# A change to a kernel

A Trainium2 kernel in Tile. Each change is traced through the code before it is run; then its result is given, and at the end why.

## The inputs

From the reference program:

~~~python
D_MODEL = 2048
BATCH = 1
SEQ = 256
DEPTH = 1
CHUNK = 64
MIX_W = D_MODEL // 2
N_BRANCH = 3
LRU_W = MIX_W
LRU_BLOCKS = 16
LRU_BW = LRU_W // LRU_BLOCKS
CONV_W = 4
LRU_C = 8.0
ATT_HEADS = 8
ATT_HD = MIX_W // ATT_HEADS
ATT_LEFT_CHUNKS = 8
ATT_BAND = (ATT_LEFT_CHUNKS + 1) * CHUNK
MAX_REL = 128
N_REL = 2 * MAX_REL + 1
SSM_W = MIX_W
SSM_GROUP = 16
SSM_G = SSM_W // SSM_GROUP
SSM_P = 64
FFN_HIDDEN = -(-8 * D_MODEL // (3 * 256)) * 256
IN_SPLITS = [LRU_W, LRU_W, MIX_W, MIX_W, MIX_W, SSM_W]
IN_W = sum(IN_SPLITS) + N_BRANCH * D_MODEL
NORM_EPS = 1e-6
MASK_VALUE = -1e30
kernel_name = "hybrid_gated_lru_chunkattn_s5_encoder"
~~~

The reference program's inputs, by name, type and shape:

~~~text
x: float32 [1, 256, 2048]
norm_mix_g: float32 [1, 2048]
w_in: float32 [1, 2048, 12288]
gate_bias: float32 [1, 3, 2048]
lru_conv_w: float32 [1, 4, 1024]
lru_conv_b: float32 [1, 1024]
lru_wa: float32 [1, 16, 64, 64]
lru_ba: float32 [1, 1024]
lru_wx: float32 [1, 16, 64, 64]
lru_bx: float32 [1, 1024]
lru_lambda: float32 [1, 1024]
attn_rel_bias: float32 [1, 8, 257]
ssm_a_re: float32 [1, 64, 64]
ssm_a_im: float32 [1, 64, 64]
ssm_b_re: float32 [1, 64, 64, 16]
ssm_b_im: float32 [1, 64, 64, 16]
ssm_c_re: float32 [1, 64, 16, 64]
ssm_c_im: float32 [1, 64, 16, 64]
ssm_d: float32 [1, 1024]
ssm_log_step: float32 [1, 64]
ssm_w_glu: float32 [1, 1024, 2048]
w_branch: float32 [1, 3, 1024, 2048]
w_out: float32 [1, 2048, 2048]
norm_ffn_g: float32 [1, 2048]
w_ffn_gate: float32 [1, 2048, 5632]
w_ffn_up: float32 [1, 2048, 5632]
w_ffn_down: float32 [1, 5632, 2048]
norm_final_g: float32 [2048]
~~~

## The kernel

This version passes the check below. Parts that the changes do not touch are left out, as marked.

~~~python
import math
from contextlib import ExitStack
import numpy as np
import concourse.bass as bass
import concourse.tile as tile
from concourse import mybir
from concourse._compat import with_exitstack
F32 = mybir.dt.float32
F32R = mybir.dt.float32r
BF16 = mybir.dt.bfloat16
I32 = mybir.dt.int32
AF = mybir.ActivationFunctionType
ALU = mybir.AluOpType
AX = mybir.AxisListType
P = 128
S = 256
D = 2048
KT = D // P
MW = 1024
HID = 5632
NH = 8
EPS = 1e-6
MASK = -1e30
UK = 2
RAWB = 4
LEAD = 5
PARTB = 3
AHEAD = 2
WARM = 9
NORM_STEP = 13
ROOM = 0.4
LO_WEIGHT = 1.22
ROOM_ACT = 1.5
W_AP = 0.2
W_MIN = 0.15
MAGIC = 12582912.0
LOG2E = 1.4426950408889634
LN2_HI = 0.693359375
LN2_LO = -2.12194440e-4
TWO_PI = 2.0 * math.pi
# ... lines 41 to 43 left out
SIN_S = 6.283185005187988
RB_EXT = 384
C_ID = 0
C_IOTA = 128
C_BM = 384
C_CM = 386
C_HPI = 390
C_TINY = 391
C_N = 392
R_G1, R_G2, R_CW, R_CB, R_BA, R_BX, R_LAM, R_D, R_S5 = 0, 16, 32, 64, 72, 80, 88, 96, 104
R_N = 200
class Meter:
    def __init__(self, eng, load, key, weigh):
        self._eng, self._load, self._key, self._weigh = eng, load, key, weigh
    def __getattr__(self, name):
        fn = getattr(self._eng, name)
        def call(*args, **kw):
            self._load[self._key] += self._weigh(name, args, kw)
            return fn(*args, **kw)
        return call
def _free(ap):
    n = 1
    for s in ap.shape[1:]:
        n *= s
    return n
def _weigh_vec(name, args, kw):
    n = _free(args[0]) / 960.0
    per = {"tensor_scalar": 0.55, "tensor_copy": 0.8, "memset": 0.55, "tensor_tensor_scan": 2.0}.get(name, 1.0)
    if name in ("tensor_scalar", "scalar_tensor_tensor") and not isinstance(args[2], float):
        return W_AP + n
    return W_MIN + per * n
def _weigh_act():
    tables = {AF.Exp: {0}, AF.Tanh: {0, 11}, AF.Gelu_apprx_tanh: {11}, AF.Sin: {9}, AF.Sqrt: {3}}
    now = [3]
    def weigh(name, args, kw):
        if name == "dma_start":
            return 0.05
        w = 0.2 + _free(args[0]) / 1200.0
        if name == "activation":
            need = tables.get(args[2])
            if need and now[0] not in need:
                now[0] = min(need)
                w += 0.3
            if "accum_out" in kw:
                w += 0.1
        return w
    return weigh
def _weigh_pe(name, args, kw):
    n = _free(args[0])
    return 0.109 if name == "transpose" else (0.2267 if n == 512 else 0.0009 * n + 0.02)
@with_exitstack
def trunk(
# ... lines 96 to 98 left out
):
    nc = tc.nc
    ctx.enter_context(tc.manual_schedule())
    state = {"done": 0}
    load = {"vec": 0.0, "act": 0.0, "pe": 0.0}
    vec = Meter(nc.vector, load, "vec", _weigh_vec)
    act = Meter(nc.scalar, load, "act", _weigh_act())
    pe = Meter(nc.tensor, load, "pe", _weigh_pe)
    pool = nc.gpsimd
    x, out, w_in, w_glu, w_out = x[0], out[0], w_in[0], ssm_w_glu[0], w_out[0]
    w_gate, w_up, w_down = w_ffn_gate[0], w_ffn_up[0], w_ffn_down[0]
    const = ctx.enter_context(tc.tile_pool(name="const", bufs=1))
    wp = ctx.enter_context(tc.tile_pool(name="wp", bufs=3))
    big = ctx.enter_context(tc.tile_pool(name="big", bufs=1))
    tp = ctx.enter_context(tc.tile_pool(name="tp", bufs=2))
    pm = ctx.enter_context(tc.tile_pool(name="pm", bufs=4, space=bass.MemoryType.PSUM))
    ps = ctx.enter_context(tc.tile_pool(name="ps", bufs=2, space=bass.MemoryType.PSUM))
    taken = {"sm": -9}
    def sm(name):
        taken["sm"] = state["done"]
        return ps.tile([P, 512], F32, tag="sm", name=name, bufs=2)
    def sm_free():
        while state["done"] < taken["sm"] + 1:
            yield None
    xa = big.tile([P, 2, D], F32, tag="A", name="xa")
    xf = big.tile([P, KT, S], F32, tag="B", name="xf")
    cst = const.tile([P, C_N], F32, name="cst")
    prm = const.tile([P, R_N], F32, name="prm")
    warm = tp.tile([P, 512], BF16, tag="t", name="warm")
    wsc = const.tile([P, 1], F32, name="wsc")
    pool.memset(warm, 0.0)
    pool.memset(wsc, 1.0)
    wps = sm("warm_ps")
    for _ in range(WARM):
        pe.matmul(wps, warm[:, :P], warm, start=True, stop=True)
    ident = cst[:, C_ID:C_ID + P]
    iota = cst[:, C_IOTA:C_IOTA + S]
    g1 = prm[:, R_G1:R_G1 + KT]
    def split(dst_hi, dst_lo, src, scale=None):
        if scale is None:
            act.copy(dst_hi, src)
            vec.tensor_sub(dst_lo, src, dst_hi.bitcast(F32))
        else:
            act.activation(dst_hi, src, AF.Identity, scale=scale)
            vec.scalar_tensor_tensor(dst_lo, src, scale, dst_hi.bitcast(F32), ALU.mult, ALU.subtract)
    def rstd_of(dst, ss, scr):
        v, t = scr[:, 0:2], scr[:, 2:4]
        vec.tensor_scalar(v, ss, 1.0 / D, EPS, ALU.mult, ALU.add)
        act.activation(t, v, AF.Sqrt)
        vec.reciprocal(dst, t)
        vec.tensor_mul(t, dst, dst)
        vec.tensor_mul(t, t, v)
        vec.tensor_scalar(t, t, -0.5, 1.5, ALU.mult, ALU.add)
        vec.tensor_mul(dst, dst, t)
    def expacc(dst, src, tmp):
        xc, kf, r = (tmp[:, i] for i in range(3))
        ki = tmp[:, 3].bitcast(I32)
        vec.tensor_scalar(xc, src, -104.0, 89.0, ALU.max, ALU.min)
        vec.tensor_scalar(kf, xc, LOG2E, MAGIC, ALU.mult, ALU.add)
        vec.tensor_scalar(kf, kf, MAGIC, None, ALU.subtract)
        vec.scalar_tensor_tensor(r, kf, -LN2_HI, xc, ALU.mult, ALU.add)
        vec.scalar_tensor_tensor(r, kf, -LN2_LO, r, ALU.mult, ALU.add)
        vec.tensor_scalar(ki, kf, 127.0, 0.0, ALU.add, ALU.max)
        vec.tensor_scalar(ki, ki, 23, None, ALU.logical_shift_left)
        yield 0
        vec.tensor_scalar(xc, r, 1.0 / 5040, None, ALU.mult)
        for c in (720, 120, 24, 6, 2, 1):
            vec.scalar_tensor_tensor(xc, xc, 1.0 / c, r, ALU.add, ALU.mult)
        vec.tensor_scalar(xc, xc, 1.0, None, ALU.add)
        vec.tensor_mul(dst, xc, ki.bitcast(F32))
        yield 0
    steps = []
    raws, his, los = {}, {}, {}
    on_load, on_step, place = {}, {}, {}
    late, late_pe = {}, {}
    def later(n, fn):
        late.setdefault(state["done"] + n, []).append(fn)
    def later_pe(n, fn):
        late_pe.setdefault(state["done"] + n, []).append(fn)
    def add_job(src, kt, c0, body, pre=None):
        for k0 in range(0, kt, UK):
            steps.append((src, k0, c0, body, kt, pre if k0 == 0 else None))
    def load_unit(i):
        if i >= len(steps):
            return
        if i in on_load:
            on_load[i]()
        src, k0, c0 = steps[i][:3]
        raw = wp.tile([P, UK, 512], F32, tag="raw", name="raw", bufs=RAWB)
        raws[i] = raw
        if i > 1:
            nc.sync.dma_start(
                raw, src[k0 * P:(k0 + UK) * P, c0:c0 + 512].rearrange("(k p) n -> p k n", p=P))
        else:
            for kk in range(UK):
                if i == 0:
                    nc.sync.dma_start(xf[:, kk, :], x_fm[:, kk, :])
                nc.sync.dma_start(raw[:, kk, :], src[(k0 + kk) * P:(k0 + kk + 1) * P, c0:c0 + 512])
    def hi_part(i, kk=slice(None)):
        if i >= len(steps):
            return
        if i not in his:
            if i in place:
                his[i], los[i] = place[i]()
            else:
                his[i] = wp.tile([P, UK, 512], F32R, tag="hi", name="hi", bufs=PARTB)
                los[i] = wp.tile([P, UK, 512], F32R, tag="lo", name="lo", bufs=PARTB)
        act.copy(his[i][:, kk, :], raws[i][:, kk, :])
    def lo_part(i, kk=slice(None)):
        if i < len(steps):
            vec.tensor_sub(los[i][:, kk, :], raws[i][:, kk, :], his[i][:, kk, :].bitcast(F32))
    def as_body(get_x, evac):
        acc = {}
        def body(i, k0, kt):
            xh, xl = get_x()
            if k0 == 0:
                for h in range(2):
                    acc[h] = pm.tile([P, 512], F32, tag="mm", name="mm")
            hi, lo = his.pop(i), los.pop(i)
            raws.pop(i)
            for kk in range(UK):
                k = k0 + kk
                for h in range(2):
                    hs = slice(h * P, (h + 1) * P)
                    pe.matmul(acc[h], xh[:, k, hs], hi[:, kk, :], start=k == 0, stop=False)
                    pe.matmul(acc[h], xl[:, k, hs], hi[:, kk, :], start=False, stop=False)
                    pe.matmul(acc[h], xh[:, k, hs], lo[:, kk, :], start=False, stop=k == kt - 1)
            if k0 + UK == kt:
                evac(dict(acc))
        return body
    xth = big.tile([P, KT, S], F32R, tag="TH", name="xth")
    xtl = big.tile([P, KT, S], F32R, tag="TL", name="xtl")
    def transpose_tokens(src, kt0, name):
        t = sm(name)
        for i in range(2):
            for h in range(2):
                pe.transpose(t[:, i * S + h * P:i * S + (h + 1) * P], src(h, kt0 + i), ident)
        return t
    def load_x(c):
        if c > 0:
            nc.sync.dma_start(xf[:, 2 * c:2 * c + 2, :], x_fm[:, 2 * c:2 * c + 2, :])
    def load_xa(i):
        h, q = divmod(i, 2)
        nc.sync.dma_start(xa[:, h, q * MW:(q + 1) * MW], x[h * P:(h + 1) * P, q * MW:(q + 1) * MW])
    def prep_x(c):
        for k in (2 * c, 2 * c + 1):
            split(xth[:, k, :], xtl[:, k, :], xf[:, k, :], g1[:, k:k + 1])
    mix = ctx.enter_context(ExitStack())
    mx = mix.enter_context(tc.tile_pool(name="mx", bufs=1))
    ss = const.tile([P, 2], F32, name="ss")
    scr = const.tile([P, 4], F32, name="scr")
    rstd = const.tile([P, 2], F32, name="rstd")
    ssx = const.tile([P, 2, 2], F32, name="ssx")
    def x_square(i):
        h, q = divmod(i, 2)
        junk = mx.tile([P, MW], F32, tag="bd", name="junk")
        act.activation(junk, xa[:, h, q * MW:(q + 1) * MW], AF.Square, accum_out=ssx[:, h, q:q + 1])
        if i == 3:
            vec.tensor_reduce(ss, ssx, AX.X, ALU.add)
            rstd_of(rstd, ss, scr)
    u = mx.tile([P, NH, S], F32, name="u")
    yt = {}
    O_LX, O_LG, O_Q, O_K, O_V, O_U, O_G = 0, 1024, 2048, 3072, 4096, 5120, 6144
    ready = set()
    def proj_job(off, evac, pre=None):
        def when_normed(acc):
            later(max(1, NORM_STEP + 1 - state["done"]), lambda: evac(acc))
        add_job(w_in, KT, off, as_body(lambda: (xth, xtl), when_normed), pre)
    def fm_evac(name, dst):
        def evac(acc):
            t = tp.tile([P, 2, 512], F32, tag="t", name="tm")
            for h in range(2):
                act.activation(t[:, h, :], acc[h], AF.Identity, scale=rstd[:, h:h + 1])
            def turn():
                for m in (0, 2):
                    tt = transpose_tokens(lambda h, k: t[:, h, k * P:(k + 1) * P], m, "fm_ps")
                    later(1, lambda m=m, tt=tt: act.copy(dst(m), tt.rearrange("p (k s) -> p k s", k=2)))
                later(2, lambda: ready.add(name))
            later_pe(1, turn)
        return evac
    for hf in range(2):
        proj_job(O_U + hf * 512, fm_evac(f"u{hf}", lambda m, hf=hf: u[:, 4 * hf + m:4 * hf + m + 2, :]))
    lru = {}
    def lru_dst(hf, i):
        def dst(m):
            if (hf, i) not in lru:
                lru[hf, i] = mx.tile([P, 4, S + 3], F32, tag="m4", name=("xp", "gt")[i], bufs=5)
                if i == 0:
                    pool.memset(lru[hf, i][:, :, 0:3], 0.0)
            t = lru[hf, i]
            return t[:, m:m + 2, 3:] if i == 0 else t[:, m:m + 2, :S]
        return dst
# ... lines 291 to 295 left out
    def gate_jobs(br):
        def bias():
            if br == 0:
                merged[0] = big.tile([P, 2, D], F32, tag="B", name="merged")
                gb[br] = merged[0]
            else:
                gb[br] = big.tile([P, 2, D], F32, tag="A", name=f"gb{br}")
            act.dma_start(gb[br][:, 0, :], gate_bias[0, br].partition_broadcast(P))
        def pre():
            later_pe(3, bias)
        for n in range(4):
            cs = slice(n * 512, (n + 1) * 512)
            def evac(acc, cs=cs):
                g = gb[br]
                for h in (1, 0):
                    vec.scalar_tensor_tensor(g[:, h, cs], acc[h], rstd[:, h:h + 1], g[:, 0, cs], ALU.mult, ALU.add)
                def squash():
                    for h in range(2):
                        act.activation(g[:, h, cs], g[:, h, cs], AF.Tanh, scale=0.5)
                later(1, squash)
            proj_job(O_G + br * D + n * 512, evac, pre if n == 0 else None)
    def branch_jobs(br, need):
        for n in range(4):
# ... lines 319 to 322 left out
            if br == 2:
                def evac_glu(acc, tg=tg):
                    def do():
                        t = tp.tile([P, 2, 512], F32, tag="t", name="tg")
                        for h in range(2):
                            act.activation(t[:, h, :], acc[h], AF.Tanh, scale=0.5)
                        tg[0] = t
                    later(1, do)
                add_job(w_glu, NH, n * 512, as_body(get, evac_glu), pre)
                pre = None
            def evac(acc, n=n, cs=cs, tg=tg):
                def do():
                    g, m = gb[br], merged[0]
# ... lines 336 to 353 left out
    def merged_transposes(n):
        if n == 0:
            mt[0] = (big.tile([P, KT, S], F32R, tag="TH", name="mth"), big.tile([P, KT, S], F32R, tag="TL", name="mtl"))
        mh, ml = mt[0]
        for k0 in (4 * n, 4 * n + 2):
            t = transpose_tokens(lambda h, k: merged[0][:, h, k * P:(k + 1) * P], k0, "mt_ps")
            v = t.rearrange("p (k s) -> p k s", k=2)
            later(1, lambda k0=k0, v=v: split(mh[:, k0:k0 + 2, :], ml[:, k0:k0 + 2, :], v))
# ... lines 362 to 364 left out
    def qkv_dst(nm, hf):
        def dst(m):
            if (nm, hf) not in qkv:
                qkv[nm, hf] = mx.tile([P, 4, S], F32, tag="m4", name=nm, bufs=5)
            return qkv[nm, hf][:, m:m + 2, :]
        return dst
    for hf in range(2):
        for nm, off in (("q", O_Q), ("k", O_K)):
            proj_job(off + hf * 512, fm_evac(f"{nm}{hf}", qkv_dst(nm, hf)))
        def evac_v(acc, hf=hf):
            qkv["v", hf] = mx.tile([P, 2, 512], F32, tag="m4", name="v", bufs=5)
            for h in range(2):
                act.activation(qkv["v", hf][:, h, :], acc[h], AF.Identity, scale=rstd[:, h:h + 1])
            later(1, lambda: ready.add(f"v{hf}"))
# ... lines 379 to 383 left out
    def gen_lru():
        lam = prm[:, R_LAM:R_LAM + 8]
        lp = const.tile([P, 9, 8], F32, name="lp")
        ab, e, s, s2, pl, sp2, sp4n, hba, hbx = (lp[:, i, :] for i in range(9))
        vec.scalar_tensor_tensor(ab, lam, -1.0, lam, ALU.mult, ALU.min)
        yield from expacc(e, ab, const.tile([P, 4, 8], F32, name="ea"))
# ... lines 390 to 406 left out
        lt = big.tile([P, 4, 4, S], F32, tag="A", name="lt")
        for hf in range(2):
            bd = mx.tile([P, 2, 4, P], F32, tag="bd", name="bd")
# ... lines 410 to 414 left out
            xc = mx.tile([P, 4, S + 3], F32, tag="m4", name="xc", bufs=5)[:, :, :S]
# ... lines 416 to 421 left out
            for m in range(4):
                j = 4 * hf + m
                def col(r):
                    return prm[:, r + j:r + j + 1]
                for c in range(1, 4):
# ... lines 427 to 475 left out
            if hf == 0:
                while "s5prep" not in ready:
                    yield None
                yt[0] = tuple(mx.tile([P, NH, S], F32R, tag=f"y{i}", name=f"ya{i}") for i in range(2))
# ... lines 480 to 483 left out
    def gen_att():
        while "q0" not in ready:
            yield None
        rbs = mx.tile([NH, RB_EXT], F32, tag="pt", name="rbs", bufs=2)
# ... lines 488 to 494 left out
        first = True
        for hf in range(2):
            bt = mx.tile([P, 2, 4, P], F32, tag="bd", name="bt")
# ... lines 498 to 504 left out
            if first:
                yt[1] = tuple(mx.tile([P, NH, S], F32R, tag=f"y{i}", name=f"yb{i}") for i in range(2))
                first = False
            q, k, v = (qkv[n, hf] for n in "qkv")
            for pr in range(2):
                s = mx.tile([P, 2, 384], F32, tag="s", name="s")
                st = mx.tile([P, 3, 2, 2], F32, tag="st", name="st", bufs=2)
# ... lines 512 to 553 left out
                for i in range(2):
                    pt = mx.tile([P, 384], F32, tag="pt", name="pt", bufs=2)
# ... lines 556 to 576 left out
    sbc, sbu = (tc.dram_tile([2, NH, P, S], F32R, name=f"s5_{n}") for n in "bu")
    def to_scratch(dst, b0, src):
        st = mx.tile([P, 2, 2, S], F32R, tag="T2", name="stage")
        act.copy(st[:, 0], src)
        yield 0
        vec.tensor_sub(st[:, 1], src, st[:, 0].bitcast(F32))
        yield 1
        for i in range(2):
            pool.dma_start(dst[i, b0:b0 + 2].rearrange("b p s -> p b s"), st[:, i])
        yield 1
    def load_bc(b):
        bc = mx.tile([P, 2, 4, S], F32R, tag="bc", name="bc")
        for i, src, order in ((0, sbc, (0, 0, 1)), (1, sbu, (0, 1, 0))):
            for k, part in enumerate(order):
                pool.dma_start(bc[32 * k:32 * k + 32, i], src[part, b].rearrange("(j p) s -> p j s", p=32))
        return bc
    def gen_s5():
        ci = mx.tile([P, 2, 32, 16], F32, tag="y0", name="s5ci")
        bt = mx.tile([P, NH, S], F32, tag="y1", name="s5bt")
        act.dma_start(ci, ssm_c)
        act.dma_start(bt, ssm_b)
        sp = mx.tile([P, 11, 32], F32, name="s5par")
# ... lines 599 to 601 left out
        tmp = mx.tile([P, 4, 32], F32, tag="T1", name="eb", bufs=2)
# ... lines 603 to 617 left out
        act.activation(w0, f, AF.Sin, scale=SIN_S)
# ... lines 619 to 638 left out
        tmp = mx.tile([P, 2, 32, 16], F32, tag="bc", name="s5ct")
        co = mx.tile([P, 2, 32, 16], F32, name="s5co")
# ... lines 641 to 668 left out
        for b in range(NH):
            ct = mx.tile([P, 2, 4, 2, 16], F32, tag="ct", name="ct")
# ... lines 671 to 675 left out
            for sb in range(2):
# ... lines 677 to 683 left out
                t1 = mx.tile([P, 2, 512], F32, tag="T1", name="t1", bufs=2)
                t2 = mx.tile([P, 2, 512], F32, tag="T2", name="t2")
# ... lines 686 to 716 left out
    def gen_tab():
# ... lines 718 to 720 left out
        for s in range(16):
            while s5["tab"] < s - 1:
                yield None
            cs_ = mx.tile([P, 2, S], F32, tag="cs", name="cs", bufs=2)
            q = mx.tile([P, 2, S], F32, tag="sn", name="sn", bufs=2)
            mg = mx.tile([P, 2, S], F32, tag="mg", name="mg", bufs=2)
# ... lines 727 to 739 left out
    def gen_bu():
        bc = s5["load"]
        for s in range(16):
# ... lines 743 to 747 left out
            pt = ps.tile([P, 2, 512], F32, tag="bu", name="bu", bufs=1)
            for i in range(2):
                jj = 2 * sb + i
                for r in range(2):
                    pe.matmul(pt[:, r, i * S:(i + 1) * S], bc[:96, 0, jj, r * P:(r + 1) * P], bc[:96, 1, jj, :],
                              start=True, stop=True)
            yield 1
            s5["bu"][s] = pt
            if sb == 1 and b < 7:
                yield 1
                while f"u{(b + 1) // 4}s" not in ready:
                    yield None
                bc = load_bc(b + 1)
                yield 4
    def gen_yc():
        while "br1" not in ready:
            yield None
        yield 1
        yt[2] = tuple(mx.tile([P, NH, S], F32R, tag=f"y{i}", name=f"yc{i}") for i in range(2))
        for b in range(0, NH, 2):
# ... lines 768 to 770 left out
            act.activation(u[:, b:b + 2], u[:, b:b + 2], AF.Gelu_apprx_tanh)
            act.copy(yt[2][0][:, b:b + 2], u[:, b:b + 2])
            yield 0
            vec.tensor_sub(yt[2][1][:, b:b + 2], u[:, b:b + 2], yt[2][0][:, b:b + 2].bitcast(F32))
            yield 0
    ORDER = ("bu", "tab", "lru", "att", "s5", "yc")
    bgs = {"tab": gen_tab(), "lru": gen_lru(), "att": gen_att(), "s5": gen_s5(), "yc": gen_yc()}
    held = {}
    def bg_turn(end):
        while load["vec"] + LO_WEIGHT < end + ROOM and load["act"] < end + ROOM_ACT:
            for name in ORDER:
                if name not in bgs or held.get(name, 0) > state["done"]:
                    continue
                h = next(bgs[name], "end")
                if h == "end":
                    del bgs[name]
                elif h is None or h > 0:
                    held[name] = state["done"] + (h or 1)
                if h is not None:
                    break
            else:
                return
    def drain(name):
        names = {"lru": ("lru",), "att": ("att",), "s5": ("s5", "tab", "bu", "yc")}[name]
        while any(n in bgs for n in names):
            taken["sm"] = -9
            for n in ORDER:
                if n in names and n in bgs and next(bgs[n], "end") == "end":
                    del bgs[n]
    for c in range(8):
        on_load[c] = lambda c=c: load_x(c)
    for i in range(4):
        on_load[8 + i] = lambda i=i: load_xa(i)
        on_step[NORM_STEP - 3 + i] = lambda i=i: x_square(i)
    def load_params():
        nc.sync.dma_start(cst, consts)
        nc.sync.dma_start(prm[:, R_G2:], params[:, R_G2:])
    on_load[12] = load_params
    fx = {}
    ss4 = const.tile([P, 2, 4], F32, name="ss4")
    rstd2 = const.tile([P, 2], F32, name="rstd2")
    def after_mix():
        mix.close()
        fp = ctx.enter_context(tc.tile_pool(name="fp", bufs=1))
        fx["fp"] = fp
        fx["h2"] = tuple(fp.tile([P, KT, S], F32R, tag=t, name=t) for t in ("h2h", "h2l"))
        def residual():
            fx["x2"] = big.tile([P, 2, D], F32, tag="A", name="x2")
            act.dma_start(fx["x2"], x.rearrange("(h p) d -> p h d", p=P))
        later_pe(2, residual)
    for n in range(4):
        cs = slice(n * 512, (n + 1) * 512)
        def evac_out(acc, n=n, cs=cs):
            def add():
                x2 = fx["x2"]
                for h in range(2):
                    vec.scalar_tensor_tensor(x2[:, h, cs], acc[h], 0.5, x2[:, h, cs], ALU.mult, ALU.add)
                later(1, square)
                later_pe(1, turn)
            def square():
                sq = tp.tile([P, 2, 512], F32, tag="t", name="sq")
                for h in range(2):
                    act.activation(sq[:, h, :], fx["x2"][:, h, cs], AF.Square, accum_out=ss4[:, h, n:n + 1])
                if n == 3:
                    def norm():
                        vec.tensor_reduce(ss, ss4, AX.X, ALU.add)
                        rstd_of(rstd2, ss, scr)
                    later(1, norm)
            def turn():
                for k0 in (4 * n, 4 * n + 2):
                    t = transpose_tokens(lambda h, k: fx["x2"][:, h, k * P:(k + 1) * P], k0, "h2_ps")
                    def parts(k0=k0, t=t):
                        h2h, h2l = fx["h2"]
                        for i in range(2):
                            split(h2h[:, k0 + i, :], h2l[:, k0 + i, :], t[:, i * S:(i + 1) * S],
                                  prm[:, R_G2 + k0 + i:R_G2 + k0 + i + 1])
                    later(1, parts)
            later(1, add)
        add_job(w_out, KT, n * 512, as_body(lambda: mt[0], evac_out), after_mix if n == 0 else None)
    sq3 = const.tile([P, 2, 4], F32, name="sq3")
    at = {}
    parts = ((0, 6), (6, 11))
    def load_gain():
        fx["gf"] = big.tile([P, 2, D], F32, tag="B", name="gf")
        act.dma_start(fx["gf"][:, 0, :], norm_final_g.partition_broadcast(P))
    def ffn_up(part, n, n0):
        sg = {}
        def evac_gate(acc):
            def do():
                t = fx["fp"].tile([P, 2, 512], F32, tag="sg", name="sg", bufs=2)
                for h in range(2):
                    act.activation(t[:, h, :], acc[h], AF.Silu, scale=rstd2[:, h:h + 1])
                sg[0] = t
            later(1, do)
        def evac_up(acc):
            kb = 4 * (n - n0)
            def do():
                if n == n0:
                    at[part] = tuple(fx["fp"].tile([P, 24, S], F32R, tag=f"at{i}", name=f"at{i}") for i in range(2))
                t = sg[0]
                for h in range(2):
                    vec.scalar_tensor_tensor(t[:, h, :], acc[h], rstd2[:, h:h + 1], t[:, h, :], ALU.mult, ALU.mult)
                later_pe(1, turn)
            def turn():
                for k0 in (0, 2):
                    tt = transpose_tokens(lambda h, k: sg[0][:, h, k * P:(k + 1) * P], k0, "at_ps")
                    v = tt.rearrange("p (k s) -> p k s", k=2)
                    ks = slice(kb + k0, kb + k0 + 2)
                    later(1, lambda ks=ks, v=v: split(at[part][0][:, ks, :], at[part][1][:, ks, :], v))
            later(1, do)
        add_job(w_gate, KT, n * 512, as_body(lambda: fx["h2"], evac_gate),
                (lambda: later_pe(2, load_gain)) if n == 0 else None)
        add_job(w_up, KT, n * 512, as_body(lambda: fx["h2"], evac_up))
    for part, (n0, n1) in enumerate(parts):
        for n in range(n0, n1):
            ffn_up(part, n, n0)
        for c in range(4):
            cs = slice(c * 512, (c + 1) * 512)
            src, kt = w_down[n0 * 512:n1 * 512], 4 * (n1 - n0)
            if part == 1 and c == 3:
                break
            def evac_down(acc, part=part, c=c, cs=cs):
                def add():
                    x2 = fx["x2"]
                    for h in range(2):
                        vec.tensor_add(x2[:, h, cs], x2[:, h, cs], acc[h])
                    if part == 1:
                        later(1, square)
                def square():
                    x2 = fx["x2"]
                    sq = tp.tile([P, 2, 512], F32, tag="t", name="sq")
                    for h in range(2):
                        act.activation(sq[:, h, :], x2[:, h, cs], AF.Square, accum_out=sq3[:, h, c:c + 1])
                    later(1, scale)
                def scale():
                    x2 = fx["x2"]
                    for h in range(2):
                        vec.tensor_mul(x2[:, h, cs], x2[:, h, cs], fx["gf"][:, 0, cs])
                        if c == 2:
                            vec.tensor_reduce(sq3[:, h, 3:4], sq3[:, h, 0:3], AX.X, ALU.add)
                            vec.tensor_scalar(sq3[:, h, 3:4], sq3[:, h, 3:4], 1.0 / D, EPS, ALU.mult, ALU.add)
                later(1, add)
            add_job(src, kt, c * 512, as_body(lambda part=part: at[part], evac_down))
    rstd3 = const.tile([P, 2], F32, name="rstd3")
    scr3 = const.tile([P, 2, 4], F32, name="scr3")
    kept = []
    n_res = 8 // UK
    base = len(steps)
    def resident(i):
        q = i // n_res
        if i % n_res == 0:
            pool_, tags = ((big, ("TH", "TL")), (fx["fp"], ("h2h", "h2l")))[q]
            kept.append(tuple(pool_.tile([P, 8, 512], F32R, tag=t, name="res") for t in tags))
        return tuple(t[:, (i % n_res) * UK:(i % n_res + 1) * UK, :] for t in kept[q])
    for i in range(2 * n_res):
        place[base + i] = lambda i=i: resident(i)
    units = []
    cs3 = slice(1536, 2048)
    def finish(h, acc):
        x2 = fx["x2"]
        xv = x2[:, h, cs3]
        sq = tp.tile([P, 2, 512], F32, tag="t", name="sq")
        v, t, w, v2 = (scr3[:, h, i:i + 1] for i in range(4))
        fin = tp.tile([P, 512], F32, tag="t", name="fin")
        for q, vq in ((0, v), (1, v2)):
            qs = slice(q * S, (q + 1) * S)
            vec.tensor_add(xv[:, qs], xv[:, qs], acc[:, qs])
            act.activation(sq[:, 0, qs], xv[:, qs], AF.Square, accum_out=vq)
        vec.tensor_scalar(t, v, 1.0 / D, sq3[:, h, 3:4], ALU.mult, ALU.add)
        vec.tensor_mul(fin[:, :S], xv[:, :S], fx["gf"][:, 0, 1536:1536 + S])
        vec.scalar_tensor_tensor(v, v2, 1.0 / D, t, ALU.mult, ALU.add)
        act.activation(t, v, AF.Sqrt)
        vec.tensor_mul(fin[:, S:], xv[:, S:], fx["gf"][:, 0, 1536 + S:2048])
        r = rstd3[:, h:h + 1]
        vec.reciprocal(r, t)
# ... lines 946 to 948 left out
        o = out[h * P:(h + 1) * P, :]
        for on_act, xs, c0 in ((False, x2[:, h, :512], 0), (True, x2[:, h, 1024:1536], 1024),
                               (False, x2[:, h, 512:1024], 512), (True, fin, 1536)):
            if on_act:
                act.activation(xs, xs, AF.Identity, scale=r)
            else:
                vec.tensor_scalar(xs, xs, r, None, ALU.mult)
            nc.sync.dma_start(o[:, c0:c0 + 512], xs)
    def last_body(i, k0, kt):
        ah, al = at[1]
        n0 = len(units)
        units.extend((his[i][:, kk, :], los[i][:, kk, :]) for kk in range(UK))
        todo = [(0, k) for k in range(n0, len(units))]
        if len(units) == kt:
            todo += [(1, k) for k in range(kt)]
        for h, k in todo:
            if k == 0:
                last_acc[h] = pm.tile([P, 512], F32, tag="mm", name="mm")
            hi, lo = units[k]
            hs = slice(h * P, (h + 1) * P)
            pe.matmul(last_acc[h], ah[:, k, hs], hi, start=k == 0, stop=False)
            pe.matmul(last_acc[h], al[:, k, hs], hi, start=False, stop=False)
            pe.matmul(last_acc[h], ah[:, k, hs], lo, start=False, stop=k == kt - 1)
            if k == kt - 1:
                finish(h, last_acc[h])
    last_acc = {}
    add_job(src, kt, 1536, last_body, lambda: act.activation(wsc, cst[:, C_HPI:C_HPI + 1], AF.Sqrt))
    nc.sync.dma_start(prm[:, :R_G2], params[:, :R_G2])
    act.activation(wsc, wsc, AF.Sqrt)
    for i in range(LEAD):
        load_unit(i)
    for i in range(AHEAD):
        for kk in range(UK):
            k = UK * i + kk
            split(xth[:, k, :], xtl[:, k, :], xf[:, k, :], g1[:, k:k + 1])
            hi_part(i, kk)
            lo_part(i, kk)
    for d in range(len(steps)):
        state["done"] = d
        src, k0, c0, body, kt, pre = steps[d]
        for key in ("vec", "act"):
            load[key] = max(load[key], load["pe"])
        load_unit(d + LEAD)
        if d + AHEAD < 8:
            prep_x(d + AHEAD)
        hi_part(d + AHEAD)
        if pre is not None:
            pre()
        if d in on_step:
            on_step[d]()
        for fn in late.pop(d, ()):
            fn()
        body(d, k0, kt)
        for fn in late_pe.pop(d, ()):
            fn()
        if d > NORM_STEP:
            bg_turn(load["pe"])
        lo_part(d + AHEAD)
_INS = ["x", "w_in", "gate_bias", "attn_rel_bias", "ssm_w_glu", "w_branch", "w_out",
        "w_ffn_gate", "w_ffn_up", "w_ffn_down", "norm_final_g"]
def _laid_out(inp):
    cols = lambda a: np.asarray(a).reshape(-1, P).T
    step = np.repeat(np.asarray(inp["ssm_log_step"])[0].reshape(32, 2), 64, axis=1)
    params = np.concatenate([cols(a) for a in (
        inp["norm_mix_g"], inp["norm_ffn_g"], inp["lru_conv_w"], inp["lru_conv_b"], inp["lru_ba"], inp["lru_bx"],
        inp["lru_lambda"], inp["ssm_d"], inp["ssm_a_re"], inp["ssm_a_im"], step)], axis=1)
    bd = np.zeros((2, 64, 2, 2, 4, 2, 64), np.float32)
    for i, w in enumerate((inp["lru_wa"], inp["lru_wx"])):
        w = np.asarray(w)[0].reshape(2, 4, 2, 64, 64)
        for e in range(2):
            bd[e, :, :, i, :, e, :] = w[:, :, e].transpose(2, 0, 1, 3)
    ssm_b = np.zeros((8, 4, 2, 16, 2, 2, 64), np.float32)
    ssm_c = np.zeros((2, 64, 2, 32, 16), np.float32)
    for i in range(2):
        b = np.asarray(inp[("ssm_b_re", "ssm_b_im")[i]])[0].reshape(8, 4, 2, 64, 16)
        c = np.asarray(inp[("ssm_c_re", "ssm_c_im")[i]])[0].reshape(32, 2, 16, 64)
        for g in range(2):
            ssm_b[:, :, g, :, i, g, :] = b[:, :, g].transpose(0, 1, 3, 2)
            ssm_c[g, :, i] = c[:, g].transpose(2, 0, 1)
    ssm_b = ssm_b.reshape(8, P, S).transpose(1, 0, 2)
    x_fm = np.asarray(inp["x"])[0].T.reshape(KT, P, S).transpose(1, 0, 2)
    return {"x_fm": x_fm, "params": params, "lru_bd": bd.reshape(P, 2, 2, 4, P), "ssm_b": ssm_b,
            "ssm_c": ssm_c.reshape(P, 2, 32, 16), "consts": _consts()}
def _consts():
    c = np.zeros((P, C_N), np.float32)
    c[:, C_ID:C_ID + P] = np.eye(P, dtype=np.float32)
    c[:, C_IOTA:C_IOTA + S] = np.arange(S, dtype=np.float32) - S // 2
    p = np.arange(P)
    for g in range(2):
        c[:, C_BM + g] = p // 64 == g
        c[:, C_CM + g] = (p // 16) % 2 == g
        c[:, C_CM + 2 + g] = -((p // 16) % 2 == g).astype(np.float32)
    c[:, C_HPI] = math.pi / 2
    c[:, C_TINY] = 1e-34
    return c
def kernel(**inputs):
    import concourse.bacc as _bacc
    import concourse.tile as _tile
    from concourse.bass_utils import run_bass_kernel_spmd as _run
    nc = _bacc.Bacc("TRN2", target_bir_lowering=False, num_devices=1)
    arrays, args = {}, []
    extra = _laid_out(inputs)
    for name in _INS + list(extra):
        a = np.ascontiguousarray(extra[name] if name in extra else inputs[name])
        arrays[f"in_{name}"] = a
        args.append(nc.dram_tensor(f"in_{name}", a.shape, mybir.dt.from_np(a.dtype), kind="ExternalInput").ap())
    args.append(nc.dram_tensor("out_0", (1, S, D), F32, kind="ExternalOutput").ap())
    with _tile.TileContext(nc, schedule_with_timeline_sim=True) as tc:
        trunk(tc, *args)
    r = _run(nc, [arrays], core_ids=[0])
    return r.results[0]["out_0"]
~~~

## The check

Each version is built for the chip and then run in the instruction-level simulator with its race detector on. The run must end, and the outputs must be finite and agree with the reference within bounds. A version can fail by a data race, a semaphore race, a deadlock, NaN or inf, wrong values, a read of memory that it has not written, or a refusal by the build. The simulator fills memory that was never written with NaN and refuses most reads of bytes that still belong to an earlier tile. Tile gives a tile its slot at its first write; tiles of one tag take their slots in the order in which the code first writes them, while other ready work may be reordered; a deadlock over slots is found when the kernel is built.

## Change 1, to the kernel above

~~~diff
--- before.py
+++ after.py
@@ -28,6 +28,7 @@
 AHEAD = 2
 WARM = 9
 NORM_STEP = 13
+NQ = 2
 ROOM = 0.4
 LO_WEIGHT = 1.22
 ROOM_ACT = 1.5
@@ -170,6 +171,7 @@
     steps = []
     raws, his, los = {}, {}, {}
     on_load, on_step, place = {}, {}, {}
+    paired = {}
     late, late_pe = {}, {}
     def later(n, fn):
         late.setdefault(state["done"] + n, []).append(fn)
@@ -183,6 +185,8 @@
             return
         if i in on_load:
             on_load[i]()
+        if i in paired:
+            return
         src, k0, c0 = steps[i][:3]
         raw = wp.tile([P, UK, 512], F32, tag="raw", name="raw", bufs=RAWB)
         raws[i] = raw
@@ -203,9 +207,14 @@
             else:
                 his[i] = wp.tile([P, UK, 512], F32R, tag="hi", name="hi", bufs=PARTB)
                 los[i] = wp.tile([P, UK, 512], F32R, tag="lo", name="lo", bufs=PARTB)
-        act.copy(his[i][:, kk, :], raws[i][:, kk, :])
+        if i in paired:
+            paired[i].high(i)
+        else:
+            act.copy(his[i][:, kk, :], raws[i][:, kk, :])
     def lo_part(i, kk=slice(None)):
-        if i < len(steps):
+        if i in paired:
+            paired[i].low(i)
+        elif i < len(steps):
             vec.tensor_sub(los[i][:, kk, :], raws[i][:, kk, :], his[i][:, kk, :].bitcast(F32))
     def as_body(get_x, evac):
         acc = {}
@@ -818,6 +827,29 @@
             fx["x2"] = big.tile([P, 2, D], F32, tag="A", name="x2")
             act.dma_start(fx["x2"], x.rearrange("(h p) d -> p h d", p=P))
         later_pe(2, residual)
+    def left_sums(k0, t):
+        h2h, h2l = fx["h2"]
+        if k0 == 0:
+            fx["sum"] = big.tile([P, NQ, 2, 4, P], F32R, tag="B", name="lsum")
+            fx["acc"] = fx["fp"].tile([P, 2, 512], F32, name="acc")
+        w = tp.tile([P, 2, 512], F32, tag="t", name="lw")
+        a = w[:, 0, :].rearrange("p (k s) -> p k s", k=2)
+        sf = w[:, 1, :].rearrange("p (i s) -> p i s", i=4)
+        for i in range(2):
+            act.activation(a[:, i], t[:, i * S:(i + 1) * S], AF.Identity, scale=prm[:, R_G2 + k0 + i:R_G2 + k0 + i + 1])
+        a11, a21, a12, a22 = a[:, 0, :P], a[:, 0, P:], a[:, 1, :P], a[:, 1, P:]
+        def sums():
+            act.copy(h2h[:, k0:k0 + 2, :], a)
+            vec.tensor_add(sf[:, 0], a21, a22)
+            vec.tensor_sub(sf[:, 1], sf[:, 0], a11)
+            vec.tensor_sub(sf[:, 2], a11, a21)
+            vec.tensor_sub(sf[:, 3], a12, sf[:, 1])
+            def low():
+                act.copy(fx["sum"][:, k0 // 2, 0], sf)
+                vec.tensor_sub(h2l[:, k0:k0 + 2, :], a, h2h[:, k0:k0 + 2, :].bitcast(F32))
+                vec.tensor_sub(fx["sum"][:, k0 // 2, 1], sf, fx["sum"][:, k0 // 2, 0].bitcast(F32))
+            later(1, low)
+        later(1, sums)
     for n in range(4):
         cs = slice(n * 512, (n + 1) * 512)
         def evac_out(acc, n=n, cs=cs):
@@ -841,6 +873,9 @@
                     t = transpose_tokens(lambda h, k: fx["x2"][:, h, k * P:(k + 1) * P], k0, "h2_ps")
                     def parts(k0=k0, t=t):
                         h2h, h2l = fx["h2"]
+                        if k0 < 2 * NQ:
+                            left_sums(k0, t)
+                            return
                         for i in range(2):
                             split(h2h[:, k0 + i, :], h2l[:, k0 + i, :], t[:, i * S:(i + 1) * S],
                                   prm[:, R_G2 + k0 + i:R_G2 + k0 + i + 1])
@@ -870,20 +905,169 @@
                 t = sg[0]
                 for h in range(2):
                     vec.scalar_tensor_tensor(t[:, h, :], acc[h], rstd2[:, h:h + 1], t[:, h, :], ALU.mult, ALU.mult)
-                later_pe(1, turn)
-            def turn():
-                for k0 in (0, 2):
+                fx["turn"] = turn
+            def turn(k0s=(0, 2)):
+                for k0 in k0s:
                     tt = transpose_tokens(lambda h, k: sg[0][:, h, k * P:(k + 1) * P], k0, "at_ps")
                     v = tt.rearrange("p (k s) -> p k s", k=2)
                     ks = slice(kb + k0, kb + k0 + 2)
                     later(1, lambda ks=ks, v=v: split(at[part][0][:, ks, :], at[part][1][:, ks, :], v))
             later(1, do)
-        add_job(w_gate, KT, n * 512, as_body(lambda: fx["h2"], evac_gate),
-                (lambda: later_pe(2, load_gain)) if n == 0 else None)
+        add_job(w_gate, KT, n * 512, as_body(lambda: fx["h2"], evac_gate))
         add_job(w_up, KT, n * 512, as_body(lambda: fx["h2"], evac_up))
+    class Pair:
+        def __init__(self, n, q, block):
+            self.n, self.q, self.block = n, q, block
+        def load(self, i):
+            if "raw" not in fx:
+                fx["raw"] = big.tile([P, 2, 4, 512], F32, tag="TL", name="praw")
+                fx["mixed"] = big.tile([P, 2, 2, 2, 512], F32R, tag="TH", name="pmix")
+            if not hasattr(self, "raw"):
+                self.first = i
+                fx["turns"] = fx.get("turns", 0) + 1
+                self.raw = fx["raw"][:, fx["turns"] % 2]
+            two = i - self.first
+            for j, src in enumerate((w_gate, w_up) if two == 0 else (w_up, w_gate)):
+                k = 2 * self.q + two
+                nc.sync.dma_start(self.raw[:, 2 * two + j, :], src[k * P:(k + 1) * P, self.n * 512:(self.n + 1) * 512])
+        def mix(self, i):
+            if i == self.first:
+                self.t = [tp.tile([P, 2, 512], F32, tag="t", name="mix")]
+                vec.tensor_sub(self.t[0], self.raw[:, 1:3], self.raw[:, 0:2])
+        def high(self, i):
+            mixed, raw = fx["mixed"], self.raw
+            if i == self.first:
+                act.copy(mixed[:, 0, 0], self.t[0])
+                act.copy(his[i][:, 0, :], raw[:, 0])
+            else:
+                act.copy(mixed[:, 1, 0], self.t[1])
+                act.copy(his[i], raw[:, 2:4])
+        def low(self, i):
+            mixed, raw = fx["mixed"], self.raw
+            if i == self.first:
+                t = tp.tile([P, 2, 512], F32, tag="t", name="mix")
+                self.t.append(t)
+                vec.tensor_sub(t[:, 0], raw[:, 2], self.t[0][:, 0])
+                vec.tensor_sub(t[:, 1], raw[:, 3], t[:, 0])
+                vec.tensor_sub(mixed[:, 0, 1], self.t[0], mixed[:, 0, 0].bitcast(F32))
+                vec.tensor_sub(los[i][:, 0, :], raw[:, 0], his[i][:, 0, :].bitcast(F32))
+            else:
+                vec.tensor_sub(mixed[:, 1, 1], self.t[1], mixed[:, 1, 0].bitcast(F32))
+                vec.tensor_sub(los[i], raw[:, 2:4], his[i].bitcast(F32))
+        def body(self, i, k0, kt):
+            b, q = self.block, self.q
+            mixed, lsum = fx["mixed"], fx["sum"]
+            hi, lo = his.pop(i), los.pop(i)
+            def x(kk, h):
+                return tuple(t[:, 2 * q + kk, h * P:(h + 1) * P] for t in fx["h2"])
+            def s(j):
+                return tuple(lsum[:, q, p, j] for p in range(2))
+            def m(t, j):
+                return tuple(mixed[:, t, p, j] for p in range(2))
+            if i == self.first:
+                if q == 0:
+                    b["p5"], b["p1"] = sm("p5"), sm("p1")
+                    b["p67"] = ps.tile([P, 2, 512], F32, tag="bu", name="p67", bufs=1)
+                todo = ((b["p5"], s(0), m(0, 0)), (b["p67"][:, 1], s(2), m(0, 1)),
+                        (b["p1"], x(0, 0), (hi[:, 0], lo[:, 0])))
+            else:
+                if q == 0:
+                    b["d"] = [pm.tile([P, 512], F32, tag="mm", name="mm") for _ in range(4)]
+                d = b["d"]
+                todo = ((b["p67"][:, 0], s(1), m(1, 0)), (d[2], x(1, 1), m(1, 1)),
+                        (d[0], x(1, 0), (hi[:, 1], lo[:, 1])), (d[1], s(3), (hi[:, 0], lo[:, 0])))
+            for j, (acc, (xh, xl), (wh, wl)) in enumerate(todo):
+                pe.matmul(acc, xh, wh, start=q == 0, stop=False)
+                pe.matmul(acc, xl, wh, start=False, stop=False)
+                pe.matmul(acc, xh, wl, start=False, stop=q == NQ - 1 and (j == 0 or i == self.first))
+    def ffn_block(part, n, n0):
+        b = {}
+        order = "p0 p0 g p1 p1 u u g g g g g u u u u".split()
+        nxt = {"g": 2 * NQ, "u": 2 * NQ}
+        last = {c: max(i for i, o in enumerate(order) if o == c) for c in "gu"}
+        seen = set()
+        def classic(col, first, final):
+            def body(i, k0, kt):
+                xh, xl = fx["h2"]
+                hi, lo = his.pop(i), los.pop(i)
+                raws.pop(i)
+                for kk in range(UK):
+                    k = k0 + kk
+                    for h in range(2):
+                        acc = b["d"][2 * h + col]
+                        hs = slice(h * P, (h + 1) * P)
+                        pe.matmul(acc, xh[:, k, hs], hi[:, kk, :], start=first and col == 1 and h == 1 and kk == 0,
+                                  stop=False)
+                        pe.matmul(acc, xl[:, k, hs], hi[:, kk, :], start=False, stop=False)
+                        pe.matmul(acc, xh[:, k, hs], lo[:, kk, :], start=False,
+                                  stop=final and kk == UK - 1)
+                if final:
+                    later(1, silu if col == 0 else product)
+            return body
+        def silu():
+            t = b["sg"]
+            for h in range(2):
+                vec.tensor_add(t[:, h, :], t[:, h, :], b["d"][2 * h])
+                act.activation(t[:, h, :], t[:, h, :], AF.Silu, scale=rstd2[:, h:h + 1])
+        def product():
+            t, u = b["sg"], fx["acc"]
+            for h in range(2):
+                vec.tensor_add(u[:, h, :], u[:, h, :], b["d"][2 * h + 1])
+            for h in range(2):
+                vec.scalar_tensor_tensor(t[:, h, :], u[:, h, :], rstd2[:, h:h + 1], t[:, h, :], ALU.mult, ALU.mult)
+            fx["turn"] = turn
+            if n == n0 + parts[part][1] - parts[part][0] - 1:
+                later_pe(1, fx.pop("turn"))
+        def turn(k0s=(0, 2)):
+            kb = 4 * (n - n0)
+            if n == n0:
+                at[part] = tuple(fx["fp"].tile([P, 24, S], F32R, tag=f"at{i}", name=f"at{i}") for i in range(2))
+            for k0 in k0s:
+                tt = transpose_tokens(lambda h, k: b["sg"][:, h, k * P:(k + 1) * P], k0, "at_ps")
+                v = tt.rearrange("p (k s) -> p k s", k=2)
+                ks = slice(kb + k0, kb + k0 + 2)
+                later(1, lambda ks=ks, v=v: split(at[part][0][:, ks, :], at[part][1][:, ks, :], v))
+        def sum1():
+            t, u = fx["fp"].tile([P, 2, 512], F32, tag="sg", name="sg", bufs=2), fx["acc"]
+            b["sg"] = t
+            act.copy(t[:, 0], b["p1"])
+            vec.tensor_add(u[:, 0], t[:, 0], b["p67"][:, 0])
+        def sum2():
+            t, u = b["sg"], fx["acc"]
+            vec.tensor_add(t[:, 1], u[:, 0], b["p67"][:, 1])
+            vec.tensor_add(u[:, 0], u[:, 0], b["p5"])
+        def sum3():
+            vec.tensor_add(fx["acc"][:, 1], b["sg"][:, 1], b["p5"])
+        for i, o in enumerate(order):
+            pre = None
+            if i == 0:
+                def pre():
+                    def turns():
+                        t = fx.pop("turn", None)
+                        if t is not None:
+                            t((0,))
+                            later_pe(1, lambda: t((2,)))
+                    later_pe(7, turns)
+                    for m, fn in enumerate((sum1, sum2, sum3)):
+                        later(5 + m, fn)
+            if o[0] == "p":
+                if i in (0, 3):
+                    pair = Pair(n, int(o[1]), b)
+                paired[len(steps)] = pair
+                steps.append((None, 0, 0, pair.body, KT, pre))
+            else:
+                col = "gu".index(o)
+                k0 = nxt[o]
+                nxt[o] += 2
+                first = o not in seen
+                seen.add(o)
+                steps.append(((w_gate, w_up)[col], k0, n * 512, classic(col, first, i == last[o]), KT, pre))
     for part, (n0, n1) in enumerate(parts):
         for n in range(n0, n1):
-            ffn_up(part, n, n0)
+            if n == 0:
+                ffn_up(part, n, n0)
+            else:
+                ffn_block(part, n, n0)
         for c in range(4):
             cs = slice(c * 512, (c + 1) * 512)
             src, kt = w_down[n0 * 512:n1 * 512], 4 * (n1 - n0)
@@ -910,7 +1094,8 @@
                             vec.tensor_reduce(sq3[:, h, 3:4], sq3[:, h, 0:3], AX.X, ALU.add)
                             vec.tensor_scalar(sq3[:, h, 3:4], sq3[:, h, 3:4], 1.0 / D, EPS, ALU.mult, ALU.add)
                 later(1, add)
-            add_job(src, kt, c * 512, as_body(lambda part=part: at[part], evac_down))
+            add_job(src, kt, c * 512, as_body(lambda part=part: at[part], evac_down),
+                    (lambda: later_pe(2, load_gain)) if part == 1 and c == 0 else None)
     rstd3 = const.tile([P, 2], F32, name="rstd3")
     scr3 = const.tile([P, 2, 4], F32, name="scr3")
     kept = []
@@ -989,6 +1174,8 @@
         for key in ("vec", "act"):
             load[key] = max(load[key], load["pe"])
         load_unit(d + LEAD)
+        if d + LEAD + 1 in paired:
+            paired[d + LEAD + 1].load(d + LEAD + 1)
         if d + AHEAD < 8:
             prep_x(d + AHEAD)
         hi_part(d + AHEAD)
@@ -1004,6 +1191,8 @@
         if d > NORM_STEP:
             bg_turn(load["pe"])
         lo_part(d + AHEAD)
+        if d + AHEAD + 1 in paired:
+            paired[d + AHEAD + 1].mix(d + AHEAD + 1)
 _INS = ["x", "w_in", "gate_bias", "attn_rel_bias", "ssm_w_glu", "w_branch", "w_out",
         "w_ffn_gate", "w_ffn_up", "w_ffn_down", "norm_final_g"]
 def _laid_out(inp):
~~~

### Trace

1. Hunks, in order.
- `NQ = 2` and the dict `paired` are added.
- `load_unit`, `hi_part` and `lo_part` divert paired steps; the `hi`/`lo` tiles are still allocated.
- `left_sums` adds `lsum` (big, tag B), `acc` (fp) and `lw` (tp, tag t). It is called for k0 = 0, 2.
- `ffn_up` defers `turn` through `fx["turn"]` and drops `load_gain`.
- `Pair` adds `praw` (TL), `pmix` (TH), `mix` (t), PSUM `p5`/`p1` (sm), `p67` (bu) and four `mm` tiles.
- `ffn_block` is 16 steps per n ≥ 1, with `sum1..3`, `silu`, `product` and its own `turn`, which allocates `at`.
- `load_gain` moves to part 1, c = 0.
- The main loop calls `load(d+6)` and `mix(d+3)`.

2. Algebra. A's rows are token halves and its columns are k-tiles; B's columns are gate and up.
- `raw` = (b11, b12, b22, b21), since `two == 1` swaps the order to `(w_up, w_gate)`.
- `sf` = S1 = a21+a22, S2 = S1−a11, S3 = a11−a21, S4 = a12−S2.
- `t[0]` = (T1 = b12−b11, T3 = b22−b12), and `t[1]` = (T2 = b22−T1, b21−T2).
- p5 = S1·T1, p67[1] = S3·T3, p1 = a11·b11, p67[0] = S2·T2.
- d[2] = a22·(b21−T2), d[0] = a12·b21, d[1] = S4·b22.
- The sums give t0 = P1, t1 = P1+P6+P7, u0 = P1+P6+P5 and u1 = t1+P5.

Adding d[0], d[2], d[1], d[3] yields C11, C21, C12, C22, the Winograd form with correct signs.

3. Coverage and flags. `order` holds six g and six u steps, each running k0 = 4, 6, …, 14, so k = 4..15; the pairs cover 0..3. d[0..2] get `start=q == 0` at block step 1, before the first g at step 2. d[3] starts at `first and col == 1 and h == 1 and kk == 0`, step 5. Every accumulator has a bank of its own, `p67`'s halves being 2 KiB each, so no `start` clears another group's bits.

4. Pair timing, block starting at step s.
- p0 loads at s−6 and s−5. `mix` at s−3 needs `raw[:, 2]`, which has been loaded by then.
- `high`/`low` run at s−2 and s−1, and the bodies at s and s+1.
- p1 (first = s+3) loads into the other half, `turns % 2`. It rewrites `mixed[:, 0]` at s+1, after body s, and `mixed[:, 1]` at s+2, after body s+1.
- On first steps only `his[i][:, 0]` is written and only `hi[:, 0]` is read.

Each read follows its write in trace order.

5. Tag t, two slots. After w_out job 0 ends at e, `sq` is written at e+2. Both `lw` tiles are written at e+3 and last read at e+5, and the next `sq` comes at e+10. The `mix` tiles live s−3..s−2, s−2..s−1, s..s+1 and s+1..s+2, never three at once. `square` in the down jobs runs only for part 1, after all blocks.

6. Tags in big. `lsum` (8192 B) is first written at e+5. `merged` feeds `mt`, which job 0 has consumed in full by e. The call site of `merged_transposes` is left out. `praw` and `pmix` are 16384 B each, equal to TL and TH. They are first written 6 and 2 steps before block 1, inside the 16 steps of `ffn_up(0)`, after w_out's last read of `mt`. `gf` follows `lsum`'s last read in block 10 and precedes the first `scale`. No slot cycle appears.

7. SBUF. big 65536 + wp 40960 + tp 8192 = 114688 B. fp is now 32768 + 8192 + 49152 + 4096 = 94208 B. The printed const tiles come to about 3100 B, so the total is near 212000 against about 212,800, a close margin. The printed mx tags add up as follows: m4 20800, u 8192, bd 4096, y 16384, pt 3072, s 3072, st 128, T2 4096, bc 8192, T1 8192, s5par 1408, s5co 4096, ct 1024, cs/sn/mg 12288, total 95040 B. fp opens after `mix.close()` and is smaller than mx, so the peak does not rise.

8. PSUM slots: mm 4 + sm 2 + bu 2 = 8 banks, unchanged. `p5` and `p1` hold both sm slots from s. `sum1` (s+5) frees p1 and `sum3` (late, s+7) frees p5, before `turns` at late_pe s+7. p67[0] finishes at s+4, one step ahead of `sum1`. The four `d` tiles arrive at s+1. The last of the previous holders are freed at late s, by `do` (n = 1), `product`, or the down job's `add` (n = 6). Each new vector add has at most one PSUM input.

9. Who allocates `at`, and how often? In part 0, `ffn_up`'s `do` allocates once at n = 0. Blocks 1..5 have n ≠ n0, and block 5 turns with the default `(0, 2)` through `later_pe(1, fx.pop("turn"))`. All 24 k-tiles are written into one tile pair.

10. Part 1, n0 = 6, goes through `ffn_block`, whose `turn` contains `if n == n0: at[part] = tuple(fx["fp"].tile(...))`. n = 6 is not the last block (10), so `product` leaves it in `fx["turn"]` at step 0 of block 7. `turns` then calls it twice: `t((0,))` and `later_pe(1, lambda: t((2,)))`. With s the start of block 7:
- late_pe s+7: `at[1]` = pair A, and the transposes for k0 = 0 are traced.
- late s+8: the lambda evaluates `at[part]` as A, and `split` writes A[:, 0:2].
- late_pe s+8: `n == n0` holds again, so `at[1]` = a fresh pair B.
- late s+9: `split` writes B[:, 2:4].
- Blocks 7..10 write B[:, 4:20].

The main loop runs `late.pop(d)` before `late_pe.pop(d)`, which fixes that order. No line writes B[:, 0:2].

11. Following it on. fp has `bufs=1`, so B takes the slots of tags at0 and at1 once A's only accesses, in its `split`, complete. That wait can be met and the build finds no cycle. The first down job of part 1 reads `get_x()` = `at[1]` = B, and at k = 0 issues `pe.matmul(acc[h], xh[:, k, hs], ...)` on B[:, 0, 0:128]. Those bytes were last written under A. The values happen to be the intended ones, but the simulator refuses this read of bytes that still belong to an earlier tile.

12. Remaining places. `sg` (bufs 2) is written at s+5 while the previous one waits for its turn at s+7 and s+8, which makes two live. `acc` is rewritten at s+5, after `product` read it at s. The body at step s reads `lsum`, written long before by `low`. The differences S and T are formed in fp32 before the hi/lo split, so the added rounding is small.

13. Weighing. Algebra, flags, slots and space close on printed lines. The double allocation of `at[1]` is fixed at trace time and holds on every schedule, and nothing earlier in the run was found to fail. The version is expected to build and then stop at the first matmul of part 1's down projection, on a read of `at0[:, 0, :]` that still belongs to the earlier tile.

Verdict before the run: it reads memory that it has not written, or goes out of bounds (chance of passing: 4 in 100).

### Result

The version read memory that it had not written, or went out of bounds.

~~~text
RuntimeError: Attempt to read data for sbuf tensor at0_10466 (id: 1604) accessed memory that's potentially conflicting with
  - at0_10439 (line 1024, id: 1599)
~~~

## Trying a fix

Steps 10 and 11 found this fault. The tensor being read, `at0_10466` (id 1604), is their pair B; `at0_10439` (id 1599), to which line 1024 belongs, is pair A. A repair must allocate only in the call whose `k0s` contains 0.

~~~diff
--- before.py
+++ after.py
@@ -1021,5 +1021,5 @@
         def turn(k0s=(0, 2)):
             kb = 4 * (n - n0)
-            if n == n0:
+            if n == n0 and 0 in k0s:
                 at[part] = tuple(fx["fp"].tile([P, 24, S], F32R, tag=f"at{i}", name=f"at{i}") for i in range(2))
             for k0 in k0s:
~~~

Block 6 now allocates `at[1]` once, in `t((0,))`; `t((2,))` finds the same pair, so k-tiles 0 to 19 lie in the tiles that the down jobs read. No tile or byte is added. What remains is whatever the stop hid: the last down jobs, `gf` in the slot of `lsum`, the resident weights in TH and TL, and the values. Those slots follow their last readers in the code, so a pass is likely. Chance of passing: 85 in 100.

The patched version passed the check.

The pass confirms the cure: one pair for part 1 receives every k-tile. Nothing is given up, and no order is added. "A repair must allocate only in the call whose `k0s` contains 0" is too strong: allocating once per part at any point after `fp` is opened and before the first `split` would do, as `do` does for part 0. The pass does not extend to a chip, on which the patched version was not run.

## Why change 1 failed

The check supplies the rule: the simulator refuses most reads of bytes that still belong to an earlier tile, whatever they hold. Before the change, the allocation stood in `do`, which ran once per n. On a chip, likely nothing overwrites 0:2, and `p5` and `p1` of block 8 reuse both `sm` slots, so TensorE waits for the `split` that wrote 0:2 before the read. Not run.

The trace in hindsight. The verdict before the run was right. Step 10 decided it, and step 11 followed it to the read; both hold. Step 6 left the call site of `merged_transposes` open, and step 7 counted printed tiles and tags only; its sums (114688, 94208, 95040) recount. The failing run had already got past the build, which settles space and slot cycles. The patched version, one line away, supports steps 2, 3 and 12 in the simulator.

To carry over. When a function that allocates a tile is changed to run in several calls that fill that tile together, check that the guard on the allocation holds on one call only, and that every slice read later was written under the tile object that the reader gets.
